# A change to a kernel

A Trainium2 kernel in Tile for eight cores. Each change is traced through the code before it is run; then its result is given, and at the end why.

## The inputs

From the reference program:

~~~python
D_MODEL = 2048
BATCH = 1
SEQ = 256
DEPTH = 1
N_META = 16
HEAD_DIM = 64
RWKV_HEADS = 16
RWKV_WIDTH = RWKV_HEADS * HEAD_DIM
FOX_HEADS = 16
FOX_WIDTH = FOX_HEADS * HEAD_DIM
DECAY_LORA = 96
AAA_LORA = 96
GATE_LORA = 256
D_FF = -(-8 * D_MODEL // (3 * 256)) * 256
Q_BLOCK = 128
RMS_EPS = 1e-6
GN_EPS = 64e-5
ATTN_SCALE = HEAD_DIM ** -0.5
RWKV_SPLITS = (RWKV_WIDTH, 2 * RWKV_WIDTH, 3 * RWKV_WIDTH,
               3 * RWKV_WIDTH + DECAY_LORA, 3 * RWKV_WIDTH + DECAY_LORA + AAA_LORA)
RWKV_COLS = 3 * RWKV_WIDTH + DECAY_LORA + AAA_LORA + GATE_LORA
FOX_SPLITS = (FOX_WIDTH, 2 * FOX_WIDTH, 3 * FOX_WIDTH)
FOX_COLS = 3 * FOX_WIDTH + FOX_HEADS
N_IN = RWKV_COLS + FOX_COLS + 2 * D_MODEL
kernel_name = 'hybrid_rwkv7_fox_meta_gated_block'
F32 = jnp.float32
_drawn_inputs = setup_float32
def setup_float32(seed: int = 0) -> dict:
    key = jax.random.key(0)
    ks = jax.random.split(key, 24)
    nrm = lambda k, shape, scale: jax.random.normal(k, shape, F32) * scale
    Dp = DEPTH
    return {
        'x': nrm(ks[0], (BATCH, SEQ, D_MODEL), 1.0),
        'meta_tokens': nrm(ks[1], (N_META, D_MODEL), 1.0),
        'norm1_g': 1.0 + nrm(ks[2], (Dp, D_MODEL), 0.05),
        'w_in': nrm(ks[3], (Dp, D_MODEL, N_IN), D_MODEL ** -0.5),
        'rwkv_mu': jax.random.uniform(ks[4], (Dp, RWKV_COLS), F32, 0.0, 1.0),
        'rwkv_w0': jax.random.uniform(ks[5], (Dp, RWKV_WIDTH), F32, -5.0, -1.0),
        'rwkv_w2': nrm(ks[6], (Dp, DECAY_LORA, RWKV_WIDTH), 0.5 * DECAY_LORA ** -0.5),
        'rwkv_a0': nrm(ks[7], (Dp, RWKV_WIDTH), 0.1),
        'rwkv_a2': nrm(ks[8], (Dp, AAA_LORA, RWKV_WIDTH), 0.5 * AAA_LORA ** -0.5),
        'rwkv_g2': nrm(ks[9], (Dp, GATE_LORA, RWKV_WIDTH), GATE_LORA ** -0.5),
        'rwkv_k_k': 0.85 + nrm(ks[10], (Dp, RWKV_WIDTH), 0.05),
        'rwkv_k_a': 1.0 + nrm(ks[11], (Dp, RWKV_WIDTH), 0.05),
        'rwkv_r_k': nrm(ks[12], (Dp, RWKV_HEADS, HEAD_DIM), 0.1),
        'rwkv_gn_w': 1.0 + nrm(ks[13], (Dp, RWKV_WIDTH), 0.05),
        'rwkv_gn_b': nrm(ks[14], (Dp, RWKV_WIDTH), 0.01),
        'fox_q_norm_g': 1.0 + nrm(ks[15], (Dp, HEAD_DIM), 0.05),
        'fox_k_norm_g': 1.0 + nrm(ks[16], (Dp, HEAD_DIM), 0.05),
        'fox_f_bias': jax.random.uniform(ks[17], (Dp, FOX_HEADS), F32, 1.0, 4.0),
        'w_branch_a': nrm(ks[18], (Dp, RWKV_WIDTH, D_MODEL), RWKV_WIDTH ** -0.5),
        'w_branch_b': nrm(ks[19], (Dp, FOX_WIDTH, D_MODEL), FOX_WIDTH ** -0.5),
        'w_o': nrm(ks[20], (Dp, D_MODEL, D_MODEL), D_MODEL ** -0.5),
        'norm2_g': 1.0 + nrm(ks[21], (Dp, D_MODEL), 0.05),
        'w_gate_up': nrm(ks[22], (Dp, D_MODEL, 2 * D_FF), D_MODEL ** -0.5),
        'w_down': nrm(ks[23], (Dp, D_FF, D_MODEL), D_FF ** -0.5),
    }
def setup_float32(seed=0):
    import zlib
    import numpy as np
    out = dict(_drawn_inputs(seed))
    spreads = {}
    factors = {'rwkv_w2': 6.449,
     'rwkv_a0': 4.238,
     'rwkv_k_k': 21.54,
     'rwkv_k_a': 3.464,
     'rwkv_gn_w': 3.502,
     'rwkv_gn_b': 28.693,
     'fox_q_norm_g': 7.979,
     'fox_k_norm_g': 5.95}
    for name, (base, spread) in spreads.items():
        noise = np.random.default_rng([zlib.crc32(name.encode()), seed]).standard_normal(out[name].shape)
        drawn = base * np.exp(spread * noise) if base else spread * noise
        out[name] = __import__('jax').numpy.asarray(drawn.astype(out[name].dtype))
    for name, factor in factors.items():
        out[name] = (out[name] * factor).astype(out[name].dtype)
    return out
def setup_inputs():
    return {k: jnp.asarray(v).astype(jnp.bfloat16) for k, v in setup_float32(0).items()}
~~~

## The kernel

This version passes the check below. Parts that the changes do not touch are left out, as marked.

~~~python
import ml_dtypes
import numpy as np
import concourse.bass as bass
from concourse import mybir
BF = mybir.dt.bfloat16
HF = mybir.dt.float16
F32 = mybir.dt.float32
ACT = mybir.ActivationFunctionType
ALU = mybir.AluOpType
AX = mybir.AxisListType
GROUPS = [list(range(8))]
ALL = ("core_a", "core_b", "hbm")
D = 2048
L = 272
KD = 16
DFF = 5632
FH = 704
C_R, C_K, C_V, C_LORA = 0, 1024, 2048, 3072
C_FQ, C_FK, C_FV, C_F, C_G = 3520, 4544, 5568, 6592, 6608
EXPC = float(np.exp(-0.5)) * 0.5
SEG = [(0, 16, 0), (16, 128, 17), (144, 128, 146)]
def input_shard_spec():
    return {
        "rwkv_w0": (None, ALL), "rwkv_w2": (None, None, ALL), "rwkv_a0": (None, ALL),
        "rwkv_a2": (None, None, ALL), "rwkv_g2": (None, None, ALL), "rwkv_k_k": (None, ALL),
        "rwkv_k_a": (None, ALL), "rwkv_r_k": (None, ALL, None), "rwkv_gn_w": (None, ALL),
        "rwkv_gn_b": (None, ALL), "w_branch_a": (None, None, ALL), "w_branch_b": (None, None, ALL),
        "w_o": (None, None, ALL), "norm2_g": (None, ALL), "w_down": (None, None, ALL),
        "x": (None, ALL, None),
    }
# ... lines 31 to 45 left out
def kernel(tc, ins, outs):
    nc = tc.nc
    pid = nc.partition_id()
    win = ins["w_in"]
    ctab = nc.inline_tensor(_consts().astype(ml_dtypes.bfloat16), name="ctab")
    sel = np.zeros((8, 128, 2, 128), np.float32)
    for c in range(8):
# ... lines 53 to 57 left out
    with ExitStack() as es:
# ... lines 59 to 64 left out
        def T(name, shape, dt=BF):
            return sb.tile(shape, dt, name=name)
        TP = T
        def PZ(shape=(128, 272), dt=F32):
            return psz.tile(list(shape), dt, name="z")
        def PW(shape=(128, 512), dt=F32):
            return psw.tile(list(shape), dt, name="w")
        def PM(shape=(128, 512), dt=F32):
            return psm.tile(list(shape), dt, name="m")
        def PT(shape=(128, 512), dt=F32):
            return pst.tile(list(shape), dt, name="t")
        mm = nc.tensor.matmul
        V, A, G = nc.vector, nc.scalar, nc.gpsimd
        LNEXP, TANH = "natural_log_exp_and_others", "exp_and_others"
# ... lines 79 to 81 left out
        def nosync(i, before):
            tc.add_manual_dep(i.ins, before.ins.name, mybir.DependencyInfo(
                mybir.DependencyClass.NoSync, mybir.DependencyReason.DATA), reason="table order")
        def rsqrt(out, in_, scale=1.0, eps=None, behind=None):
            n = in_.shape[0]
            if eps is None:
                ln = A.activation(out, in_, ACT.Ln, scale=scale)
            else:
                ln = A.activation(out, in_, ACT.Ln, scale=scale, bias=epst[0:n, eps:eps + 1])
            if behind is not None:
                nosync(ln, behind)
            return A.activation(out, out, ACT.Exp, scale=-0.5)
        e2 = tc.sbuf_pool(name="e2", bufs=1)
        e2_ = e2.__enter__()
        def T2(name, shape, dt=BF):
            return e2_.tile(shape, dt, name=name)
        wt = {n: T2(n, [128, KD, c]) for n, c in [("w_lora", 80), ("w_k", 128), ("w_r", 128), ("w_v", 128), ("w_fq", 128),
                                                  ("w_fk", 128), ("w_fv", 128), ("w_ga", 256), ("w_gb", 256)]}
        xT = T2("xT", [128, KD, L])
        wp = tc.sbuf_pool(name="wkv", bufs=1, reuse_waits="tile")
        wp_ = wp.__enter__()
        def T(name, shape, dt=BF):
            return wp_.tile(shape, dt, name=name)
        def after(dma, trig):
            tc.add_manual_dep(dma.ins, trig.ins.name, mybir.DependencyInfo(
                mybir.DependencyClass.Sync, mybir.DependencyReason.SCHED_ONLY), reason="send first")
        es.enter_context(tc.manual_schedule(engines={mybir.EngineType.SP, mybir.EngineType.PE}))
        front = tc.manual_schedule(engines={mybir.EngineType.Activation, mybir.EngineType.DVE})
        front.__enter__()
        def warm(n):
            p = PM((128, 256))
            for i in range(n):
                mm(p[:], ident, cb[:, 0:256], start=True, stop=True)
        xs, xm = T("xs", [128, 512]), T("xm", [128, 256])
        vecg = T("vecg", [16, 128])
        cb = TP("cb", [128, 13 * 128])
        nc.sync.dma_start(out=xs[:], in_=ins["x"][0, :, :].rearrange("t (q f) -> (t q) f", q=4))
        nc.scalar.dma_start(out=cb[:, 0:4 * 128], in_=ctab[:, 0:4 * 128])
        nc.scalar.dma_start(out=vecg[:], in_=ins["norm1_g"][0, :].rearrange("(k p) -> k p", p=128))
        nc.scalar.dma_start(out=xm[:], in_=ins["meta_tokens"].rearrange("t (q f) -> (t q) f", q=8))
        A.preload_act_table_set(LNEXP)
        (ident, bd4, bd8, bd1, bdm, cen, neg, up_s, up_i, lo_d, up_d, lo_n,
         ones) = [cb[:, 128 * j:128 * (j + 1)] for j in range(13)]
        def wload(name, c0, n, k0=0, k1=KD):
            t = wt[name]
            d = nc.sync.dma_start(out=t[:, k0:k1, :], in_=win[0, :, bass.ds(c0, n)].rearrange("(k p) m -> p k m", p=128)[:, k0:k1, :])
            return t, d
        vecA, vecB, vec = T("vecA", [4, 128]), T("vecB", [5, 128]), T("vec", [7, 128])
        V.memset(vecA[:], 0.0)
        V.memset(vecB[:], 0.0)
        V.memset(vec[:], 0.0)
        mu = ins["rwkv_mu"]
        lp7 = pid % 7
        w_lora = wt["w_lora"]
        nc.sync.dma_start(out=w_lora[:, :, 0:64], in_=win[0, :, bass.ds(lp7 * 64 + C_LORA, 64)].rearrange("(k p) m -> p k m", p=128))
        nc.sync.dma_start(out=w_lora[:, :, 64:80], in_=win[0, :, C_F:C_F + 16].rearrange("(k p) m -> p k m", p=128))
        nc.sync.dma_start(out=cb[:, 4 * 128:], in_=ctab[:, 4 * 128:])
        nc.sync.dma_start(out=vecA[0:3, :], in_=mu[0, 0:3072].rearrange("(j c) -> j c", j=3)[:, bass.ds(pid * 128, 128)])
        nc.sync.dma_start(out=vecA[3:4, 0:64], in_=mu[0:1, bass.ds(lp7 * 64 + 3072, 64)])
        def vload(j, n):
            t, r = (vecB, j - 3) if j < 7 else (vec, j - 7)
            nc.sync.dma_start(out=t[r:r + 1, :], in_=ins[n][0:1, :])
        vload(3, "rwkv_w0")
        vload(4, "rwkv_a0")
        vload(5, "rwkv_k_k")
        vload(6, "rwkv_k_a")
        nc.sync.dma_start(out=vecB[4:5, 64:80], in_=ins["fox_f_bias"][0:1, :])
        w2, a2, g2 = T("w2", [64, 2, 128]), T("a2", [64, 2, 128]), T("g2", [128, 2, 128])
        for t in (w2, a2):
# ... lines 151 to 157 left out
        V.memset(kpd[:], 0.0)
        dd = T("dd", [128, 275], F32)
        G.memset(dd[:], 0.0)
        chl = TP("chl", [128, L])
        G.memset(chl[:], 0.0)
        xA = TP("xA", [128, 8, 512])
        loA = TP("loA", [64, 8, L])
        yaA, ybA = TP("yaA", [128, 8, 256]), TP("ybA", [128, 8, 256])
        h2A = TP("h2A", [128, 2, 8, 256])
        xoc = TP("xoc", [32, 8, 256])
        ssA = TP("ssA", [8, 256], F32)
        mgA = [xA[:].rearrange("p r f -> p (r f)")[:, 2048 * b:2048 * b + 2048].rearrange("p (r f) -> p r f", r=8) for b in range(2)]
        col = tc.collective(replica_groups=GROUPS, shared_outs=[t[:] for t in [xA, loA, xoc, yaA, ybA, h2A, ssA]], sems=10)
        cc = col.__enter__()
        sems = iter(cc.sems)
        def gather(out, in_, pattern="R p f -> S p R f"):
            s = next(sems)
            inc = cc.remote_dma_broadcast_einops(out, in_, remote_sem=s, repeat=pattern)
            t = cc.last_trigger
            cc.wait_inc(s, inc, acquire=[out])
            return t
        bdf = T("bdf", [128, 2, 128], F32)
        V.tensor_copy(bdf[:].rearrange("p a b -> p (a b)"), cb[:, 128:384])
        ss = T("ss", [128, 2], F32)
        junk = T("junk", [128, 512])
        junk2 = T("junk2", [128, 256])
        rs = T("rs", [128, 2], F32)
        mine = T("mine", [128, KD, 32])
        g1x = T("g1x", [128, KD, 32], F32)
        rsb = T("rsb", [128, 32], F32)
        pxt = PW((128, 4, 32, 4), BF)
        for j in range(4):
            nc.tensor.transpose(pxt[:, j, :, :].rearrange("p t q -> p (t q)"), xs[:, 128 * j:128 * j + 128], ident)
        V.scalar_tensor_tensor(junk[:], xs[:], 1.0, xs[:], ALU.mult, ALU.mult, accum_out=ss[:, 0:1])
        g1 = T("g1", [128, 16], F32)
        pg1 = PT((128, 16), BF)
        nc.tensor.transpose(pg1[:], vecg[:], ident[0:16, 0:16])
        V.tensor_copy(g1[:], pg1[:])
        gq = g1x[:].rearrange("p (q j) t -> p j t q", q=4)
        gq4 = g1[:].rearrange("p (q j o) -> p j o q", j=4, o=1)
        for j in (0, 2):
            V.tensor_tensor(gq[:, j:j + 2], pxt[:, j:j + 2], gq4[:, j:j + 2].to_broadcast([128, 2, 32, 4]), ALU.mult)
        A.activation(junk2[:], xm[:], ACT.Square, accum_out=ss[:, 1:2])
        pss_ = PW((128, 32))
        mm(pss_[:], ss[:, 0:1].to_broadcast([128, 128]), bdf[:, 0, 0:128:4], start=True, stop=True)
        rsqrt(rsb[:], pss_[:], 1.0, 0)
        mine_i = V.tensor_tensor(mine[:], g1x[:], rsb[:].rearrange("p (o t) -> p o t", o=1).to_broadcast([128, KD, 32]), ALU.mult)
        pss_ = PW((128, 1))
        mm(pss_[:], bdf[:, 1, :], ss[:, 1:2], start=True, stop=True)
        rsqrt(rs[:, 1:2], pss_[:], 1.0, 0)
        warm(6)
        xmn = T("xmn", [128, 256])
        A.preload_act_table_set(TANH)
        V.tensor_scalar(xmn[:], xm[:], rs[:, 1:2], None, ALU.mult)
        gather(xA[:], mine[:].rearrange("p k t -> p (k t)"))
        pxm = PW((128, 2, 16, 8), BF)
        for j in range(2):
            lt = nc.tensor.transpose(pxm[:, j, :, :].rearrange("p t q -> p (t q)"), xmn[:, 128 * j:128 * j + 128], ident)
        V.tensor_copy(idh[:], ident)
        V.tensor_tensor(xT[:, :, 0:16].rearrange("p (q j) t -> p j t q", q=8), pxm[:],
                        g1[:].rearrange("p (q j o) -> p j o q", j=2, o=1).to_broadcast([128, 2, 16, 8]), ALU.mult)
        warm(18)
        for i in range(8):
            o_ = xT[:, 2 * i:2 * i + 2, 16:272].rearrange("p k (r t) -> p k r t", r=8)
            i_ = xA[:].rearrange("p r (k t) -> p k r t", t=32)[:, 2 * i:2 * i + 2, :, :]
            if i in (2, 5):
                A.activation(o_, i_, ACT.Copy)
            else:
                V.tensor_copy(o_, i_)
        w_k, d = wload("w_k", pid * 128 + C_K, 128)
        after(d, mine_i)
        nc.sync.dma_start(out=w2[:, 0, :], in_=ins["rwkv_w2"][0, 0:64, :])
        nc.sync.dma_start(out=w2[0:32, 1, :], in_=ins["rwkv_w2"][0, 64:96, :])
        nc.sync.dma_start(out=a2[32:64, 0, :], in_=ins["rwkv_a2"][0, 0:32, :])
        nc.sync.dma_start(out=a2[:, 1, :], in_=ins["rwkv_a2"][0, 32:96, :])
        w_r, _ = wload("w_r", pid * 128 + C_R, 128, 0, 8)
        def proj(w, c0, m, t0=0, t1=L):
            p = PZ((m, t1 - t0))
            for k in range(KD):
                mm(p[:], w[:, k, c0:c0 + m], xT[:, k, t0:t1], start=(k == 0), stop=(k == KD - 1))
            return p
        def shifted(name, w, c0, m, j, out=None, p=None, dve=False):
            p = (proj(w, c0, m) if p is None else p)[0:m, :]
            t = T(name, [m, L], F32)
            if dve:
                V.tensor_scalar(t[:], p[:], om[0:m, j:j + 1], None, ALU.mult)
            else:
                A.activation(t[:], p[:], ACT.Copy, scale=om[0:m, j:j + 1])
            o_ = t if out is None else out
            fin_i = V.scalar_tensor_tensor(o_[:, 1:L], p[:, 0:L - 1], svA[0:m, j:j + 1], t[:, 1:L], ALU.mult, ALU.add)
            if out is not None:
                G.tensor_copy(out[:, 0:1], t[:, 0:1])
                return fin_i
            return t
        zlb = T("zlb", [64, L])
        plf = PZ((80, L))
        for k in range(KD):
            mm(plf[:], w_lora[:, k, :], xT[:, k, :], start=(k == 0), stop=(k == KD - 1))
            if k == 9:
                pvA = PT((128, 4), BF)
                nc.tensor.transpose(pvA[:], vecA[:], ident[0:4, 0:4])
                svA = T("svA", [128, 4], F32)
                V.tensor_copy(svA[:], pvA[:])
                om = T("om", [128, 4], F32)
                om_i = V.tensor_scalar(om[:], svA[:], -1.0, 1.0, ALU.mult, ALU.add)
        zl_i = shifted("zl", w_lora, 0, 64, 3, zlb, plf)
        gather(loA[:], zlb[:])
        fs = slice(64, 80)
        fraw, fa = T("fraw", [128, L], F32), T("fa", [128, L], F32)
        fmin = fraw
        V.tensor_copy(fraw[fs, :], plf[64:80, :])
        w_r, d = wload("w_r", pid * 128 + C_R, 128, 8, KD)
        after(d, zl_i)
        w_v, d = wload("w_v", pid * 128 + C_V, 128)
        nc.sync.dma_start(out=vec[5:6, 0:64], in_=ins["fox_q_norm_g"][0:1, :])
        nc.sync.dma_start(out=vec[6:7, 0:64], in_=ins["fox_k_norm_g"][0:1, :])
        nc.sync.dma_start(out=vec[2:3, :], in_=ins["rwkv_r_k"].rearrange("a h n -> a (h n)"))
        nc.sync.dma_start(out=vec[3:5, :], in_=ins["norm2_g"][0, :].rearrange("(k p) -> k p", p=128))
        vload(7, "rwkv_gn_w")
        vload(8, "rwkv_gn_b")
        w_fq, _ = wload("w_fq", pid * 128 + C_FQ, 128)
        xr = TP("xr", [32, 8, 256])
        nc.sync.dma_start(out=xr[:], in_=ins["x"][0, :, :].rearrange("t (r c) -> t r c", r=8))
        w_fk, _ = wload("w_fk", pid * 128 + C_FK, 128)
        nc.sync.dma_start(out=g2[:], in_=ins["rwkv_g2"][0].rearrange("(r p) m -> p r m", p=128))
        w_fv, _ = wload("w_fv", pid * 128 + C_FV, 128)
        selt = TP("selt", [128, 2, 128])
        nc.sync.dma_start(out=selt[:], in_=seltab[bass.ds(pid, 1), :, :].rearrange("a p (h q) -> (a p) h q", h=2))
        w_ga, _ = wload("w_ga", pid * 256 + C_G, 256)
        w_gb, _ = wload("w_gb", pid * 256 + C_G + 2048, 256)
        wb = TP("wb", [128, 8, 256])
        nc.sync.dma_start(out=wb[:], in_=ins["w_branch_b"][0].rearrange("(k p) m -> p k m", p=128))
        wa = TP("wa", [128, 8, 256])
        nc.sync.dma_start(out=wa[:], in_=ins["w_branch_a"][0].rearrange("(k p) m -> p k m", p=128))
        wo = TP("wo", [128, KD, 256])
        nc.sync.dma_start(out=wo[:], in_=ins["w_o"][0].rearrange("(k p) m -> p k m", p=128))
        pk = proj(w_k, 0, 128)
        pvB = PT((128, 5), BF)
        nc.tensor.transpose(pvB[:], vecB[:], ident[0:5, 0:5])
        sv = TP("sv", [128, 16], F32)
        V.tensor_copy(sv[:, 3:7], pvB[:, 0:4])
        V.tensor_copy(sv[:, 14:15], pvB[:, 4:5])
        hv = T("hv", [128, 16], F32)
        V.tensor_scalar(hv[:, 3:7], sv[:, 3:7], 0.5, None, ALU.mult)
        V.tensor_scalar(hv[:, 7:8], sv[:, 5:6], -1.0, None, ALU.mult)
        zk = shifted("zk", w_k, 0, 128, 1, p=pk)
        def S(j, p0=0, p1=128):
            return sv[p0:p1, j:j + 1]
        omka = T("omka", [128, 1], F32)
        V.tensor_scalar(omka[:], S(6), -0.5, 1.0, ALU.mult, ALU.add)
        tw, tg = T("tw", [64, 2, L]), g1x[:].rearrange("p (a k) t -> p a (k t)", a=2)
        A.activation(tw[:], loA[:, 0:2, :], ACT.Tanh)
        sq = T("sq", [128, L])
        A.activation(sq[:], zk[:], ACT.Square, scale=S(5))
        pr = PZ((128, L))
        rn = T("rn", [128, L], F32)
        for k in range(KD):
            mm(pr[:], w_r[:, k, :], xT[:, k, :], start=(k == 0), stop=(k == KD - 1))
            if k == 7:
                pu = PW((128, L))
                for i in range(2):
                    mm(pu[:], w2[:, i, :], tw[:, i, :], start=(i == 0), stop=(i == 1))
                pa = PW((128, L))
                for i in range(2):
                    mm(pa[:], a2[:, i, :], loA[:, 1 + i, :], start=(i == 0), stop=(i == 1))
                pn = PW((128, L))
                mm(pn[:], bd1, sq[:], start=True, stop=True)
                V.tensor_scalar(rn[:], pn[:], 1e-24, None, ALU.max)
        sd = T("sd", [128, L], F32)
        A.activation(sd[:], pu[:], ACT.Tanh, scale=0.5, bias=hv[:, 3:4])
        sa = T("sa", [128, L], F32)
        A.activation(sa[:], pa[:], ACT.Tanh, scale=0.5, bias=hv[:, 4:5])
        pre6 = A.preload_act_table_set(LNEXP)
        zr = T("zr", [128, L], F32)
        A.activation(zr[:], pr[:], ACT.Copy, scale=om[:, 0:1])
        A.activation(rn[:], rn[:], ACT.Ln)
        V.tensor_scalar(dd[:, 1:17], sd[:, 0:16], 1.0, None, ALU.add)
        V.tensor_scalar(dd[:, 17:275].rearrange("p (c t) -> p c t", c=2)[:, :, 1:129],
                        sd[:, 16:272].rearrange("p (c t) -> p c t", c=2), 1.0, None, ALU.add)
        cum = T("cum", [128, 275], F32)
        V.tensor_tensor_scan(cum[:], rstm[:], dd[:], 0.0, ALU.mult, ALU.add)
        ag = T("ag", [128, L], F32)
        V.tensor_scalar(ag[:], sa[:], 0.5, 0.5, ALU.mult, ALU.add)
        c3 = cum[:, 17:275].rearrange("p (c t) -> p c t", c=2)
        cumr = T("cumr", [128, 275], F32)
        G.tensor_copy(cumr[:, 0:17], cum[:, 0:17])
        V.tensor_tensor(cumr[:, 17:275].rearrange("p (c t) -> p c t", c=2), c3,
                        c3[:, :, 64:65].to_broadcast([128, 2, 129]), ALU.subtract)
        G.tensor_tensor(ag[:], zk[:], ag[:], ALU.mult)
        V.scalar_tensor_tensor(zr[:, 1:L], pr[:, 0:L - 1], svA[:, 0:1], zr[:, 1:L], ALU.mult, ALU.add)
        Ep, Em = T("Ep", [128, 275], F32), T("Em", [128, 275], F32)
        A.activation(Ep[:], cumr[:], ACT.Exp, scale=-EXPC)
        A.activation(rn[:], rn[:], ACT.Exp, scale=-0.5)
        em_i = A.activation(Em[:], cumr[:], ACT.Exp, scale=EXPC)
        def E3(e, off):
            return e[:, 17:275].rearrange("p (c t) -> p c t", c=2)[:, :, off:off + 128]
        def X3(x, p=slice(0, 128)):
            return x[p, 16:272].rearrange("p (c t) -> p c t", c=2)
        arc, arm = T("arc", [128, 2, 2, 128]), T("arm", [128, 16])
        bt, kt = T("bt", [128, 272]), T("kt", [128, 272])
        kf, kb, zE, zEm = T("kf", [128, L], F32), T("kb", [128, L], F32), sd[:, 0:256].rearrange("p (c t) -> p c t", c=2), T("zEm", [128, 16], F32)
        G.tensor_tensor(arc[:, :, 1, :], X3(zr), E3(Ep, 1), ALU.mult)
        V.scalar_tensor_tensor(zE, X3(zk), hv[:, 7:8], E3(Ep, 0), ALU.mult, ALU.mult)
        for c, c0 in ((0, 0), (1, 144)):
            c1 = 144 + 128 * c
            V.scalar_tensor_tensor(kb[:, c0:c1], ag[:, c0:c1], S(5), rn[:, c0:c1], ALU.mult, ALU.mult)
            V.tensor_tensor(arc[:, c, 0, :], zE[:, c, :], rn[:, c1 - 128:c1], ALU.mult)
            bt_i = V.tensor_tensor(bt[:, c1 - 128:c1], kb[:, c1 - 128:c1], E3(Em, 1)[:, c, :], ALU.mult)
        warm(3)
        zv = T("zv", [128, L], F32)
        zvb = T("zvb", [128, L])
        fac = T("fac", [128, L], F32)
        A.activation(fac[:], sa[:], ACT.Identity, scale=hv[:, 6:7], bias=omka[:])
        G.tensor_tensor(kf[:], zk[:], fac[:], ALU.mult)
        G.tensor_tensor(X3(kt), X3(kf), E3(Em, 1), ALU.mult)
        btm, ktm = T("btm", [128, 16]), T("ktm", [128, 16])
        G.tensor_tensor(btm[:], kb[:, 0:16], Em[:, 1:17], ALU.mult)
        G.tensor_tensor(ktm[:], kf[:, 0:16], Em[:, 1:17], ALU.mult)
        gq = T("gq", [128, 1], F32)
        front.__exit__(None, None, None)
        s_ = next(sems)
        inc = cc.remote_dma_broadcast_einops(xoc[:], xr[:], remote_sem=s_, rearrange="R P S F -> S P R F")
        cc.wait_inc(s_, inc, acquire=[xoc[:]])
        qT = T("qT", [128, 256])
        ybt = TP("ybt", [128, 256])
# ... lines 383 to 386 left out
        def filler():
            def piece(w, c0, t0=0, t1=L):
                p = PZ((128, t1 - t0))
                for k in range(KD):
                    mm(p[:], w[:, k, c0:c0 + 128], xT[:, k, t0:t1], start=(k == 0), stop=(k == KD - 1))
                    yield p
            def squares(p):
                n = p.shape[1]
                s = wk.tile([128, L], BF, name="fsq")
                A.activation(s[:, 0:n], p[:], ACT.Square)
                c = wk.tile([128, L], F32, name="fpc")
                V.tensor_copy(c[:, 0:n], p[:])
                return s[:, 0:n], c
            def rstd(s):
                n = s.shape[1]
                pm = PZ((128, n))
                mm(pm[:], bdm, s, start=True, stop=True)
                r = wk.tile([128, L], F32, name="frs")
                marks["ln"] = rsqrt(r[:, 0:n], pm[:], 1.0, 0, pre6)
                return r
# ... lines 407 to 422 left out
            tv = zv
            nosync(A.activation(tv[:], p[:], ACT.Copy, scale=om[:, 2:3]), em_i)
            nosync(A.activation(zvb[:, 0:1], p[:, 0:1], ACT.Copy, scale=om[:, 2:3]), em_i)
            nosync(V.scalar_tensor_tensor(zvb[:, 1:L], p[:, 0:L - 1], svA[:, 2:3], tv[:, 1:L], ALU.mult, ALU.add), marks["late"])
            yield "stop"
            for p in piece(w_fq, 0, 16):
# ... lines 429 to 442 left out
            for h in range(2):
                ph = slice(64 * h, 64 * h + 64)
                V.scalar_tensor_tensor(kpd[ph, h, :], ck[ph, :], S(13, 64 * h, 64 * h + 64), r[ph, :], ALU.mult, ALU.mult)
            yield from fv_
            fb = sv[64:80, 14:15]
            nosync(A.activation(fa[fs, :], fraw[fs, :], ACT.Abs, bias=fb), marks["late"])
            nosync(G.tensor_scalar(fmin[fs, :], fraw[fs, :], fb, 0.0, ALU.add, ALU.min), marks["late"])
            A.activation(fa[fs, :], fa[fs, :], ACT.Exp, scale=-1.0)
            A.activation(fa[fs, :], fa[fs, :], ACT.Ln, bias=1.0)
            G.tensor_tensor(fmin[fs, :], fmin[fs, :], fa[fs, :], ALU.subtract)
            cc_ = fa
            V.tensor_tensor_scan(cc_[fs, :], rstm[fs, 1:2].to_broadcast([16, L]), fmin[fs, :], 0.0, ALU.mult, ALU.add)
            G.tensor_copy(chl[fs, :], cc_[fs, :])
            G.tensor_tensor(chl[96:112, :], cc_[fs, :], chl[fs, :], ALU.subtract)
            def gate(i, b=None):
                w = (w_ga, w_gb)[i // 2]
                ts = slice(0, 256) if b is None else slice(128 * b, 128 * b + 128)
                for p in piece(w, 128 * (i % 2), 16 + ts.start, 16 + ts.stop):
                    yield
                if "tanh" in marks:
                    tc.keep_in_program_order(A.activation(th[:, i, ts], p[:], ACT.Tanh, scale=0.5))
                else:
                    (V.tensor_copy if i % 2 else A.copy)(gz[:, i, ts], p[:])
                    marks["gz"].append((i, ts))
            pe = {}
            def scores(h, b):
                nk = 144 + 128 * b
                p = (PM if b else PT)((128, L))
                mm(p[:, 0:nk], qT[:, 128 * b:128 * b + 128], kpd[:, h, 0:nk], start=True, stop=False)
                mm(p[:, 0:nk], selt[:, h, :], chl[:, 0:nk], start=False, stop=False)
                mm(p[:, nk - 128:nk], ident, neg, start=False, stop=True)
                nmx, sm = T(f"nmx{h}{b}", [128, 1], F32), T(f"sm{h}{b}", [128, 1], F32)
                V.tensor_reduce(nmx[:], p[:, 0:nk], AX.X, ALU.max, negate=True)
                pe[h, b] = T(f"pe{h}{b}", [128, L])
                A.activation(pe[h, b][:, 0:nk], p[:, 0:nk], ACT.Exp, bias=nmx[:], accum_out=sm[:])
                V.reciprocal(sm[:], sm[:])
                V.tensor_scalar(pe[h, b][:, 0:nk], pe[h, b][:, 0:nk], sm[:], None, ALU.mult)
# ... lines 480 to 497 left out
            def apply(po, h, PTc0, PTc1, PTm):
                ph = slice(64 * h, 64 * h + 64)
                mm(po[ph, :], fvt[1][:, ph], PTc0[:], start=True, stop=False)
                mm(po[ph, 128:256], fvt[2][:, ph], PTc1[:], start=False, stop=False)
                mm(po[ph, :], fvt[0][:, ph], PTm[:], start=False, stop=True)
            def some(g, n):
                for _ in range(n):
                    if next(g, 1) == 1:
                        return
                    yield
# ... lines 508 to 537 left out
        def F(n):
            for _ in range(n):
                u = next(fill_, None)
                if isinstance(u, str):
                    return u
        def late_vectors():
            pv = PT((128, 7), BF)
            nc.tensor.transpose(pv[:], vec[:], ident[0:7, 0:7])
            A.activation(sv[:, 7:14], pv[:], ACT.Copy)
            nosync(V.tensor_copy(sv[64:128, 12:14], sv[0:64, 12:14]), marks["late"])
            V.tensor_scalar(gq[:], S(12), 0.125, None, ALU.mult)
# ... lines 549 to 551 left out
        def bcm(m):
            return m.rearrange("p (a f) -> p a f", a=1).to_broadcast([128, 2, 128])
        def half(c):
            H = (0, 1)
            def HT(n, shape=(128, 2, 128), dt=HF):
                return T(f"{n}_{c}", list(shape), dt)
# ... lines 558 to 585 left out
            def km(h):
                pK = PW((128, 2, 128))
                ph = slice(64 * h, 64 * h + 64)
                mm(pK[:].rearrange("p a t -> p (a t)"), kt[ph, sl], arc[ph, c, :, :].rearrange("p a t -> p (a t)"),
                   start=True, stop=True)
                V.tensor_tensor(KMs[c][:, h, :, :], pK[:], cb[:, 7 * 128:9 * 128].rearrange("p (m t) -> p m t", m=2), ALU.mult)
# ... lines 592 to 598 left out
            A.activation(AA4[:], p[:], ACT.Copy)
            def xstep(name, lhs, rhs, dt=HF, add=True):
                px = PW((128, 2, 128))
                for h in H:
                    mm(px[:, h, :], lhs[:, h, :], rhs[:, h, :], start=True, stop=True)
                o = HT(name, dt=dt)
                if add:
                    V.tensor_tensor(o[:], px[:], rhs[:], ALU.add)
                else:
                    V.tensor_copy(o[:], px[:])
                return o
            X2T = xstep("X2T", AA2[:, 0], X1T)
            km(1)
            RHS = HT("RHS", dt=BF)
            def tok_v():
                pt = PT((128, 2, 128), BF)
                nc.tensor.transpose(pt[:, 0, :], zvb[:, sl], ident)
                nc.tensor.transpose(pt[:, 1, :], arc[:, c, 0, :], ident)
                vt[c + 1] = T(f"vt{c + 1}", [128, 128])
                A.activation(vt[c + 1][:], pt[:, 0, :], ACT.Copy)
                A.activation(RHS[:, :, 0:64], pt[:, 1, :].rearrange("p (h d) -> p h d", h=2), ACT.Copy)
            def tok_k():
                pt = PT((128, 2, 128), BF)
                nc.tensor.transpose(pt[:, 0, :], bt[:, sl], ident)
                nc.tensor.transpose(pt[:, 1, :], kt[:, sl], ident)
                bk = T(f"bk{c}", [128, 2, 128])
                A.activation(bk[:], pt[:], ACT.Copy)
                btk[c + 1], ktk[c + 1] = bk[:, 0, :], bk[:, 1, :]
# ... lines 627 to 648 left out
            MM = HT("MM", (128, 2, 2, 128))
            A.activation(MM[:], p[:], ACT.Copy)
            R = xstep("R0", X4T, RHS, BF, False)
# ... lines 652 to 660 left out
            R = xstep("R1", MM[:, 1], R, BF)
# ... lines 662 to 669 left out
            R = xstep("R2", M2[:, 1], R, BF)
# ... lines 671 to 674 left out
        def meta():
            H = (0, 1)
            yield
            A1T, A1, XT = [T("m" + n, [16, 2, 16], HF) for n in ("A1T", "A1", "X1T")]
            AKT, RHS = T("mAKT", [16, 2, 16]), T("mRHS", [16, 2, 64])
            def b16(m):
                return m[0:16, 0:16].rearrange("p (a f) -> p a f", a=1).to_broadcast([16, 2, 16])
            for h in H:
                p = (PT if h else PM)((16, 3, 16))
                ph = slice(64 * h, 64 * h + 64)
                mm(p[:, 0, :], btm[ph, :], arm[ph, :], start=True, stop=True)
                mm(p[:, 1, :], arm[ph, :], btm[ph, :], start=True, stop=True)
                mm(p[:, 2, :], ktm[ph, :], arm[ph, :], start=True, stop=True)
                V.tensor_tensor(A1T[:, h, :], p[:, 0, :], up_s[0:16, 0:16], ALU.mult)
                V.tensor_tensor(A1[:, h, :], p[:, 1, :], lo_d[0:16, 0:16], ALU.mult)
                V.tensor_tensor(AKT[:, h, :], p[:, 2, :], up_s[0:16, 0:16], ALU.mult)
            V.tensor_tensor(XT[:], A1T[:], b16(idh[:]), ALU.add)
            yield
            m3 = T("m3", [16, 3, 128])
            pt = PT((16, 3, 128), BF)
            for i, src in enumerate((zvb, btm, ktm)):
                nc.tensor.transpose(pt[:, i, :], src[:, 0:16], ident)
            A.activation(m3[:], pt[:], ACT.Copy)
            vt[0], btk[0], ktk[0] = m3[:, 0, :], m3[:, 1, :], m3[:, 2, :]
            a, aT = A1, A1T
            for lev in range(4):
                p = PM((16, 3, 2, 16))
                if lev:
                    for h in H:
                        mm(p[:, 2, h, :], a[:, h, :], XT[:, h, :], start=True, stop=True)
                if lev < 3:
                    for h in H:
                        mm(p[:, 0, h, :], aT[:, h, :], a[:, h, :], start=True, stop=True)
                        mm(p[:, 1, h, :], a[:, h, :], aT[:, h, :], start=True, stop=True)
                    n = T(f"mAA{lev}", [16, 2, 2, 16], HF)
                    V.tensor_copy(n[:], p[:, 0:2])
                    a, aT = n[:, 0], n[:, 1]
                if lev:
                    n = T(f"mX{lev}", [16, 2, 16], HF)
                    V.tensor_tensor(n[:], p[:, 2], XT[:], ALU.add)
                    XT = n
                if lev == 2:
                    pR = PW((16, 2, 64))
                    for h in H:
                        mm(pR[:, h, :], AKT[:, h, :], vt[0][:, 64 * h:64 * h + 64], start=True, stop=True)
                    A.activation(RHS[:], pR[:], ACT.Copy)
                yield
            p = PM((16, 2, 64))
            for h in H:
                mm(p[:, h, :], XT[:, h, :], RHS[:, h, :], start=True, stop=True)
            A.activation(Rm[:], p[:], ACT.Copy)
            yield
        def terms():
            rk = T("rk", [128, 256])
            G.tensor_tensor(rk[:], zr[:, 16:], kf[:, 16:], ALU.mult)
            G.tensor_scalar(rk[:], rk[:], S(9), None, ALU.mult)
            pgs = T("pgs", [128, 256], F32)
            bon = T("bon", [128, 256], F32)
            pgw = T("pgw", [128, 256], F32)
            out_terms.extend([bon, pgw])
            yield
            for i in range(2):
                tc.keep_in_program_order(A.activation(tg[64 * i:64 * i + 64, :, :], loA[:, 3 + i:7:2, 16:], ACT.Exp, scale=-1.0))
                yield
            A.activation(tg, tg, ACT.Ln, bias=1.0)
            yield
            tgb = T("tgb", [128, 2, 256])
            A.activation(tgb[:], tg, ACT.Exp, scale=-1.0)
            yield
            pg = PT((128, 256))
            for i in range(2):
                mm(pg[:], g2[:, i, :], tgb[:, i, :], start=(i == 0), stop=(i == 1))
            A.activation(pgs[:], pg[:], ACT.Copy)
            yield
            pb = PT((128, 256))
            mm(pb[:], bd1, rk[:], start=True, stop=True)
            A.activation(bon[:], pb[:], ACT.Copy)
            G.tensor_tensor(bon[:], bon[:], zvb[:, 16:], ALU.mult)
            G.tensor_scalar(bon[:], bon[:], S(8), None, ALU.add)
            G.tensor_tensor(bon[:], bon[:], pgs[:], ALU.mult)
            G.tensor_scalar(pgw[:], pgs[:], S(7), None, ALU.mult)
        out_terms = []
        F(9)
        gens = [half(0), half(1), meta(), terms()]
        next(gens[0])
        F(3)
        next(gens[1])
        F(5)
        F(4)
        next(gens[2])
        next(gens[3])
        fills = [4, 4, 0, 0]
        while gens:
            keep = []
            for g, n in zip(gens, fills):
                if next(g, 1) is None:
                    F(n)
                    keep.append((g, n))
            gens, fills = [k[0] for k in keep], [k[1] for k in keep]
        bon, pgw = out_terms
        PH = [slice(0, 64), slice(64, 128)]
        esc = T("esc", [128, 2], F32)
        nosync(V.tensor_tensor(esc[:, 0:1], Ep[:, 16:17], Em[:, 17:18], ALU.mult), marks["late"])
        nosync(V.tensor_tensor(esc[:, 1:2], Ep[:, 145:146], Em[:, 146:147], ALU.mult), marks["late"])
        id2 = TP("id2", [32, 32])
        V.tensor_scalar(id2[:], ident[0:32, 0:32], 2.0, None, ALU.mult)
        S0 = [T("S00", [128, 64]), T("S01", [128, 64])]
        ya = TP("ya", [128, 256])
        GT = T("GT", [128, 64])
        Q = T("Q", [128, 2, 128])
        def qmix(c):
            pQ = PW((128, 128))
            for h, ph in enumerate(PH):
                mm(pQ[ph, :], R3[c][:, h, 0:64], RBTs[c][:, h, :], start=True, stop=True)
            V.tensor_tensor(Q[:, c, :], pQ[:], arc[:, c, 1, :], ALU.add)
        def outs_(c):
            cs = slice(128 * c, 128 * c + 128)
            pY = PW((128, 128))
            for h, ph in enumerate(PH):
# ... lines 794 to 803 left out
            sqy = T(f"sqy{c}", [128, 128])
            A.activation(sqy[:], pc[:], ACT.Square)
            cpg = T(f"cpg{c}", [128, 128], F32)
            V.tensor_tensor(cpg[:], pc[:], pgw[:, cs], ALU.mult)
# ... lines 808 to 812 left out
            V.tensor_tensor(cpg[:], cpg[:], rgn[:], ALU.mult)
            marks["ya"] = V.tensor_tensor(ya[:, cs], cpg[:], bon[:, cs], ALU.add)
            yield
        pG = PW((128, 64))
        for h, ph in enumerate(PH):
            mm(pG[ph, :], R3[0][:, h, 0:64], btk[1][:, ph], start=True, stop=True)
        for h, ph in enumerate(PH):
            V.tensor_tensor(GT[ph, :], pG[ph, :], ident[ph, ph], ALU.add)
        pS = PW((128, 64))
        for h, ph in enumerate(PH):
# ... lines 823 to 846 left out
        rgn_i, ya_i = marks["rgn"], marks["ya"]
        gather(yaA[:], ya[:])
        while "fox" not in marks:
            F(1)
        yb_i = marks["yb"]
        gather(ybA[:], ybt[:])
        pre = tc.keep_in_program_order(A.preload_act_table_set(TANH))
        nosync(pre, rgn_i)
        nosync(pre, marks["ln"])
        marks["tanh"] = True
        for i, ts in marks["gz"]:
            tc.keep_in_program_order(A.activation(th[:, i, ts], gz[:, i, ts], ACT.Tanh, scale=0.5))
        while F(1) != "g3":
            pass
# ... lines 861 to 863 left out
        def TL(name, shape, dt=BF):
            return lp.tile(shape, dt, name=name)
        T = TL
        wg = [TL(f"wg{i}", [128, 4, 640]) for i in range(4)]
        wgu6 = TL("wgu6", [128, KD, 128])
        hdA = [TL(f"hdA{i}", [128, 8, 256]) for i in range(5)] + [TL("hdA5", [128, 8, 256])]
        fin0 = TL("fin0", [128, 8, 256])
# ... lines 871 to 877 left out
        for w, off in ((wg, 0), (wu, DFF)):
            for i in range(4):
                for a, b in ([(0, 4)] if off == 0 or i < 3 else [(0, 2), (2, 4)]):
                    late.append((w[i][:, a:b], gu[:, 4 * i + a:4 * i + b, bass.ds(pid * FH + off, 640)]))
        late.append((wgu6[:, :, 0:64], gu[:, :, bass.ds(pid * FH + 640, 64)]))
        late.append((wgu6[:, :, 64:128], gu[:, :, bass.ds(pid * FH + DFF + 640, 64)]))
        for i in range(5):
            late.append((wd[:, i, :, :], dn[128 * i:128 * i + 128]))
# ... lines 886 to 889 left out
        def flow(n, trig=None):
            for _ in range(n):
                o_, i_ = next(late)
                d = nc.sync.dma_start(out=o_, in_=i_)
                if trig is not None:
                    after(d, trig)
                    trig = None
                if len(hist) >= 2:
                    after(d, hist[-2])
                hist.append(d)
# ... lines 900 to 904 left out
        TB = [slice(0, 128), slice(128, 256)]
        tt_ = {}
        def branch(i, b):
            w, y = ((wa, yaA), (wb, ybA))[i // 2]
            p = PW((128, 2, 128))
            for m in range(2):
                for k in range(8):
                    mm(p[:, m, :], w[:, k, 128 * m:128 * m + 128], y[:, k, TB[b]], start=(k == 0), stop=(k == 7))
            tt_[i, b] = T(f"t{i}{b}", [128, 2, 128], F32)
            V.scalar_tensor_tensor(tt_[i, b][:], th[:, i:i + 2, TB[b]], 1.0, p[:], ALU.add, ALU.mult)
        def merge(b):
            mg_i = V.tensor_tensor(mg[b][:], tt_[0, b][:], tt_[2, b][:], ALU.add)
            if b:
                flow(1, mg_i)
            gather(mgA[b], mg[b][:].rearrange("p m t -> p (m t)"))
# ... lines 920 to 953 left out
        def sumsq(b):
            for m in range(2):
                mm(pss[:, TB[b]], ones[:, 0:1], sq2[:, m, TB[b]], start=(m == 0), stop=(m == 1))
        def residual(b):
            for m in range(2):
                nc.tensor.transpose(pht[:, b, 128 * m:128 * m + 128], h2[:, m, TB[b]], idf[:])
# ... lines 960 to 964 left out
        def ffn_mm(p, w, c0, b):
            for k in range(KD):
                wk_ = w[k // 4][:, k % 4, c0:c0 + 128] if w is not wgu6 else w[:, k, c0:c0 + 128]
                o_, i_ = (p[:].rearrange("p (b t) -> p b t", b=2), hb[:, k // 2, k % 2]) if b is None else (p[:, TB[b]], hb[:, k // 2, k % 2, b])
                mm(o_, wk_, i_, start=(k == 0), stop=(k == KD - 1))
        def act_hidden(hd, pgt, pup, m, u0):
            g = wk.tile([128, 256], F32, name="gg")
            u = wk.tile([128, 256], F32, name="uu")
            t = wk.tile([128, 256], F32, name="tt")
            V.tensor_tensor(g[0:m, :], pgt, rst2[0:m, :], ALU.mult)
            A.activation(t[0:m, :], g[0:m, :], ACT.Tanh, scale=0.5)
            V.tensor_tensor(u[0:m, :], pup, rst2[u0:u0 + m, :], ALU.mult)
            V.scalar_tensor_tensor(t[0:m, :], t[0:m, :], 1.0, g[0:m, :], ALU.add, ALU.mult)
            V.tensor_tensor(hd, t[0:m, :], u[0:m, :], ALU.mult)
# ... lines 979 to 1004 left out
        sems = iter(cc.sems)
        ORD = (0, 1, 2, 3, 5, 4)
# ... lines 1007 to 1023 left out
        def down(b, c0, c1):
            po = PW((128, c1 - c0))
            for i in ORD:
                for r in range(8 if i < 5 else 4):
                    w, h = (wd[:, i, r, c0:c1], hdA[i][:, r]) if i < 5 else (wd6[:, r, c0:c1], hdA[i][:, 2 * r])
                    mm(po[:], h[:, TB[b]], w, start=(i == 0 and r == 0), stop=(i == 4 and r == 7))
            ob = T(f"ob{b}{c0}", [128, c1 - c0])
            V.scalar_tensor_tensor(ob[:], po[:], 0.5, h2t[:, b, c0:c1], ALU.mult, ALU.add)
            gather(fin[b][:, :, c0:c1], ob[:])
# ... lines 1033 to 1037 left out
~~~

## The check

Each version is built for the chip and then run in the instruction-level simulator with its race detector on. The run must end, and the outputs must be finite and agree with the reference within bounds. A version can fail by a data race, a semaphore race, a deadlock, NaN or inf, wrong values, a read of memory that it has not written, or a refusal by the build. The simulator fills memory that was never written with NaN and refuses most reads of bytes that still belong to an earlier tile. Tile gives a tile its slot at its first write; tiles of one tag take their slots in the order in which the code first writes them, while other ready work may be reordered; a deadlock over slots is found when the kernel is built.

## Change 1, to the kernel above

~~~diff
--- before.py
+++ after.py
@@ -135,7 +135,7 @@
         w_lora = wt["w_lora"]
         nc.sync.dma_start(out=w_lora[:, :, 0:64], in_=win[0, :, bass.ds(lp7 * 64 + C_LORA, 64)].rearrange("(k p) m -> p k m", p=128))
         nc.sync.dma_start(out=w_lora[:, :, 64:80], in_=win[0, :, C_F:C_F + 16].rearrange("(k p) m -> p k m", p=128))
-        nc.sync.dma_start(out=cb[:, 4 * 128:], in_=ctab[:, 4 * 128:])
+        wload("w_k", pid * 128 + C_K, 128, 0, 4)
         nc.sync.dma_start(out=vecA[0:3, :], in_=mu[0, 0:3072].rearrange("(j c) -> j c", j=3)[:, bass.ds(pid * 128, 128)])
         nc.sync.dma_start(out=vecA[3:4, 0:64], in_=mu[0:1, bass.ds(lp7 * 64 + 3072, 64)])
         def vload(j, n):
@@ -167,7 +167,7 @@
         xoc = TP("xoc", [32, 8, 256])
         ssA = TP("ssA", [8, 256], F32)
         mgA = [xA[:].rearrange("p r f -> p (r f)")[:, 2048 * b:2048 * b + 2048].rearrange("p (r f) -> p r f", r=8) for b in range(2)]
-        col = tc.collective(replica_groups=GROUPS, shared_outs=[t[:] for t in [xA, loA, xoc, yaA, ybA, h2A, ssA]], sems=10)
+        col = tc.collective(replica_groups=GROUPS, shared_outs=[t[:] for t in [xA, loA, xoc, yaA, ybA, h2A, ssA]], sems=11)
         cc = col.__enter__()
         sems = iter(cc.sems)
         def gather(out, in_, pattern="R p f -> S p R f"):
@@ -201,7 +201,10 @@
         pss_ = PW((128, 32))
         mm(pss_[:], ss[:, 0:1].to_broadcast([128, 128]), bdf[:, 0, 0:128:4], start=True, stop=True)
         rsqrt(rsb[:], pss_[:], 1.0, 0)
-        mine_i = V.tensor_tensor(mine[:], g1x[:], rsb[:].rearrange("p (o t) -> p o t", o=1).to_broadcast([128, KD, 32]), ALU.mult)
+        for j in range(2):
+            ks = slice(8 * j, 8 * j + 8)
+            mine_i = V.tensor_tensor(mine[:, ks], g1x[:, ks], rsb[:].rearrange("p (o t) -> p o t", o=1).to_broadcast([128, 8, 32]), ALU.mult)
+            gather(xA[:, :, 256 * j:256 * j + 256], mine[:, ks].rearrange("p k t -> p (k t)"))
         pss_ = PW((128, 1))
         mm(pss_[:], bdf[:, 1, :], ss[:, 1:2], start=True, stop=True)
         rsqrt(rs[:, 1:2], pss_[:], 1.0, 0)
@@ -209,14 +212,13 @@
         xmn = T("xmn", [128, 256])
         A.preload_act_table_set(TANH)
         V.tensor_scalar(xmn[:], xm[:], rs[:, 1:2], None, ALU.mult)
-        gather(xA[:], mine[:].rearrange("p k t -> p (k t)"))
         pxm = PW((128, 2, 16, 8), BF)
         for j in range(2):
             lt = nc.tensor.transpose(pxm[:, j, :, :].rearrange("p t q -> p (t q)"), xmn[:, 128 * j:128 * j + 128], ident)
         V.tensor_copy(idh[:], ident)
         V.tensor_tensor(xT[:, :, 0:16].rearrange("p (q j) t -> p j t q", q=8), pxm[:],
                         g1[:].rearrange("p (q j o) -> p j o q", j=2, o=1).to_broadcast([128, 2, 16, 8]), ALU.mult)
-        warm(18)
+        warm(10)
         for i in range(8):
             o_ = xT[:, 2 * i:2 * i + 2, 16:272].rearrange("p k (r t) -> p k r t", r=8)
             i_ = xA[:].rearrange("p r (k t) -> p k r t", t=32)[:, 2 * i:2 * i + 2, :, :]
@@ -224,13 +226,13 @@
                 A.activation(o_, i_, ACT.Copy)
             else:
                 V.tensor_copy(o_, i_)
-        w_k, d = wload("w_k", pid * 128 + C_K, 128)
+        w_k, d = wload("w_k", pid * 128 + C_K, 128, 4, KD)
         after(d, mine_i)
         nc.sync.dma_start(out=w2[:, 0, :], in_=ins["rwkv_w2"][0, 0:64, :])
         nc.sync.dma_start(out=w2[0:32, 1, :], in_=ins["rwkv_w2"][0, 64:96, :])
         nc.sync.dma_start(out=a2[32:64, 0, :], in_=ins["rwkv_a2"][0, 0:32, :])
         nc.sync.dma_start(out=a2[:, 1, :], in_=ins["rwkv_a2"][0, 32:96, :])
-        w_r, _ = wload("w_r", pid * 128 + C_R, 128, 0, 8)
+        w_r, _ = wload("w_r", pid * 128 + C_R, 128, 0, 4)
         def proj(w, c0, m, t0=0, t1=L):
             p = PZ((m, t1 - t0))
             for k in range(KD):
@@ -266,7 +268,7 @@
         fraw, fa = T("fraw", [128, L], F32), T("fa", [128, L], F32)
         fmin = fraw
         V.tensor_copy(fraw[fs, :], plf[64:80, :])
-        w_r, d = wload("w_r", pid * 128 + C_R, 128, 8, KD)
+        w_r, d = wload("w_r", pid * 128 + C_R, 128, 4, KD)
         after(d, zl_i)
         w_v, d = wload("w_v", pid * 128 + C_V, 128)
         nc.sync.dma_start(out=vec[5:6, 0:64], in_=ins["fox_q_norm_g"][0:1, :])
@@ -275,9 +277,12 @@
         nc.sync.dma_start(out=vec[3:5, :], in_=ins["norm2_g"][0, :].rearrange("(k p) -> k p", p=128))
         vload(7, "rwkv_gn_w")
         vload(8, "rwkv_gn_b")
+        nc.sync.dma_start(out=cb[:, 7 * 128:12 * 128], in_=ctab[:, 7 * 128:12 * 128])
         w_fq, _ = wload("w_fq", pid * 128 + C_FQ, 128)
         xr = TP("xr", [32, 8, 256])
         nc.sync.dma_start(out=xr[:], in_=ins["x"][0, :, :].rearrange("t (r c) -> t r c", r=8))
+        nc.sync.dma_start(out=cb[:, 4 * 128:7 * 128], in_=ctab[:, 4 * 128:7 * 128])
+        nc.sync.dma_start(out=cb[:, 12 * 128:], in_=ctab[:, 12 * 128:])
         w_fk, _ = wload("w_fk", pid * 128 + C_FK, 128)
         nc.sync.dma_start(out=g2[:], in_=ins["rwkv_g2"][0].rearrange("(r p) m -> p r m", p=128))
         w_fv, _ = wload("w_fv", pid * 128 + C_FV, 128)
@@ -300,20 +305,19 @@
         hv = T("hv", [128, 16], F32)
         V.tensor_scalar(hv[:, 3:7], sv[:, 3:7], 0.5, None, ALU.mult)
         V.tensor_scalar(hv[:, 7:8], sv[:, 5:6], -1.0, None, ALU.mult)
-        zk = shifted("zk", w_k, 0, 128, 1, p=pk)
         def S(j, p0=0, p1=128):
             return sv[p0:p1, j:j + 1]
         omka = T("omka", [128, 1], F32)
         V.tensor_scalar(omka[:], S(6), -0.5, 1.0, ALU.mult, ALU.add)
         tw, tg = T("tw", [64, 2, L]), g1x[:].rearrange("p (a k) t -> p a (k t)", a=2)
         A.activation(tw[:], loA[:, 0:2, :], ACT.Tanh)
+        zk = shifted("zk", w_k, 0, 128, 1, p=pk)
         sq = T("sq", [128, L])
-        A.activation(sq[:], zk[:], ACT.Square, scale=S(5))
         pr = PZ((128, L))
         rn = T("rn", [128, L], F32)
         for k in range(KD):
             mm(pr[:], w_r[:, k, :], xT[:, k, :], start=(k == 0), stop=(k == KD - 1))
-            if k == 7:
+            if k == 3:
                 pu = PW((128, L))
                 for i in range(2):
                     mm(pu[:], w2[:, i, :], tw[:, i, :], start=(i == 0), stop=(i == 1))
@@ -322,33 +326,33 @@
                     mm(pa[:], a2[:, i, :], loA[:, 1 + i, :], start=(i == 0), stop=(i == 1))
                 pn = PW((128, L))
                 mm(pn[:], bd1, sq[:], start=True, stop=True)
-                V.tensor_scalar(rn[:], pn[:], 1e-24, None, ALU.max)
         sd = T("sd", [128, L], F32)
         A.activation(sd[:], pu[:], ACT.Tanh, scale=0.5, bias=hv[:, 3:4])
+        A.activation(sq[:], zk[:], ACT.Square, scale=S(5))
         sa = T("sa", [128, L], F32)
         A.activation(sa[:], pa[:], ACT.Tanh, scale=0.5, bias=hv[:, 4:5])
         pre6 = A.preload_act_table_set(LNEXP)
-        zr = T("zr", [128, L], F32)
-        A.activation(zr[:], pr[:], ACT.Copy, scale=om[:, 0:1])
-        A.activation(rn[:], rn[:], ACT.Ln)
         V.tensor_scalar(dd[:, 1:17], sd[:, 0:16], 1.0, None, ALU.add)
         V.tensor_scalar(dd[:, 17:275].rearrange("p (c t) -> p c t", c=2)[:, :, 1:129],
                         sd[:, 16:272].rearrange("p (c t) -> p c t", c=2), 1.0, None, ALU.add)
         cum = T("cum", [128, 275], F32)
         V.tensor_tensor_scan(cum[:], rstm[:], dd[:], 0.0, ALU.mult, ALU.add)
-        ag = T("ag", [128, L], F32)
-        V.tensor_scalar(ag[:], sa[:], 0.5, 0.5, ALU.mult, ALU.add)
+        V.tensor_scalar(rn[:], pn[:], 1e-24, None, ALU.max)
+        A.activation(rn[:], rn[:], ACT.Ln)
         c3 = cum[:, 17:275].rearrange("p (c t) -> p c t", c=2)
         cumr = T("cumr", [128, 275], F32)
         G.tensor_copy(cumr[:, 0:17], cum[:, 0:17])
         V.tensor_tensor(cumr[:, 17:275].rearrange("p (c t) -> p c t", c=2), c3,
                         c3[:, :, 64:65].to_broadcast([128, 2, 129]), ALU.subtract)
+        ag = T("ag", [128, L], F32)
+        V.tensor_scalar(ag[:], sa[:], 0.5, 0.5, ALU.mult, ALU.add)
         G.tensor_tensor(ag[:], zk[:], ag[:], ALU.mult)
-        V.scalar_tensor_tensor(zr[:, 1:L], pr[:, 0:L - 1], svA[:, 0:1], zr[:, 1:L], ALU.mult, ALU.add)
         Ep, Em = T("Ep", [128, 275], F32), T("Em", [128, 275], F32)
         A.activation(Ep[:], cumr[:], ACT.Exp, scale=-EXPC)
         A.activation(rn[:], rn[:], ACT.Exp, scale=-0.5)
         em_i = A.activation(Em[:], cumr[:], ACT.Exp, scale=EXPC)
+        zr = T("zr", [128, L], F32)
+        A.activation(zr[:], pr[:], ACT.Copy, scale=om[:, 0:1])
         def E3(e, off):
             return e[:, 17:275].rearrange("p (c t) -> p c t", c=2)[:, :, off:off + 128]
         def X3(x, p=slice(0, 128)):
@@ -356,13 +360,16 @@
         arc, arm = T("arc", [128, 2, 2, 128]), T("arm", [128, 16])
         bt, kt = T("bt", [128, 272]), T("kt", [128, 272])
         kf, kb, zE, zEm = T("kf", [128, L], F32), T("kb", [128, L], F32), sd[:, 0:256].rearrange("p (c t) -> p c t", c=2), T("zEm", [128, 16], F32)
-        G.tensor_tensor(arc[:, :, 1, :], X3(zr), E3(Ep, 1), ALU.mult)
         V.scalar_tensor_tensor(zE, X3(zk), hv[:, 7:8], E3(Ep, 0), ALU.mult, ALU.mult)
         for c, c0 in ((0, 0), (1, 144)):
             c1 = 144 + 128 * c
             V.scalar_tensor_tensor(kb[:, c0:c1], ag[:, c0:c1], S(5), rn[:, c0:c1], ALU.mult, ALU.mult)
             V.tensor_tensor(arc[:, c, 0, :], zE[:, c, :], rn[:, c1 - 128:c1], ALU.mult)
             bt_i = V.tensor_tensor(bt[:, c1 - 128:c1], kb[:, c1 - 128:c1], E3(Em, 1)[:, c, :], ALU.mult)
+            if c == 0:
+                V.scalar_tensor_tensor(zr[:, 1:L], pr[:, 0:L - 1], svA[:, 0:1], zr[:, 1:L], ALU.mult, ALU.add)
+                for e in range(2):
+                    G.tensor_tensor(arc[:, e, 1, :], zr[:, 16 + 128 * e:144 + 128 * e], E3(Ep, 1)[:, e, :], ALU.mult)
         warm(3)
         zv = T("zv", [128, L], F32)
         zvb = T("zvb", [128, L])
@@ -754,13 +761,11 @@
             G.tensor_tensor(bon[:], bon[:], pgs[:], ALU.mult)
             G.tensor_scalar(pgw[:], pgs[:], S(7), None, ALU.mult)
         out_terms = []
-        F(9)
         gens = [half(0), half(1), meta(), terms()]
         next(gens[0])
-        F(3)
+        F(4)
         next(gens[1])
-        F(5)
-        F(4)
+        F(13)
         next(gens[2])
         next(gens[3])
         fills = [4, 4, 0, 0]
~~~

### Trace

1. The diff in order, without judgement.
 - Constants: the load of `cb[:, 4 * 128:]` leaves its early place on the sync queue, and k-slices 0 to 3 of `w_k` load there instead.
 - Collective: `sems=10` becomes `sems=11`.
 - `mine` is made in two halves of 8 k-slices, each with its own gather into half of each rank's 512 columns of `xA`; the single gather goes. `warm(18)` becomes `warm(10)`.
 - `w_k` then loads slices 4 to 15; `w_r` splits at 4 instead of 8.
 - The `cb` blocks return as three loads: 7 to 11, 4 to 6, and 12.
 - `zk = shifted(...)` moves below the Tanh that writes `tw`. The Square that writes `sq` leaves its place above the `pr` loop and returns below it, after the Tanh into `sd`.
 - The low-rank matmuls move from `k == 7` to `k == 3`; the `max` from `pn` into `rn`, and `ag`, `zr` and the `arc` products, move later.
 - The filler calls become 0, 4 and 13 in place of 9, 3 and 5+4.

2. Constants. Does any reader of `cb` now come before its load? The first load covers columns 0 to 511, blocks 0 to 3: `ident`, `bd4`, `bd8`, `bd1`. `bdf` copies `cb[:, 128:384]`, blocks 1 and 2. `warm` reads `ident` and `cb[:, 0:256]`. `mm(pn[:], bd1, sq[:], ...)` reads block 3. The three new loads cover 7·128 to 12·128, 4·128 to 7·128, and 12·128 to 13·128, so all nine remaining blocks are written once. The printed readers of `neg`, `up_s`, `lo_d`, `bdm` and `ones` are traced later than the three loads. Tile's dependency tracking waits on each. This is closed by the block arithmetic.

3. Weights. `w_k` slices 0:4 and 4:16 tile 0:16. `w_r` 0:4 and 4:16 do the same. `wload` is defined above its new use. `proj(w_k, ...)` and the `pr` loop come after both halves in program order, so every slice has a writer. `after(d, mine_i)` now names the second half of `mine`, which exists when it is used.

4. The split gather. Shapes: `mine[:, ks]` is [128, 8, 32], flattened to 256 columns; the destination is `xA[:, :, 0:256]`, then `xA[:, :, 256:512]`. In the old layout k·32+t filled 512 columns, so k = 0..7 occupies 0 to 255 and k = 8..15 occupies 256 to 511. The reading loop at i = 0 takes k 0,1; at i = 3 takes k 6,7; at i = 4 takes k 8,9 from the second half; at i = 7 takes k 14,15. Every column has a writer. Each gather draws its own semaphore from `next(sems)` and does its own `wait_inc` with `acquire=[out]`. One more gather needs one more semaphore, and 11 replaces 10. No increment of one half can meet the wait of the other. The DVE products have SBUF operands of matching [128, 8, 32] shape, including the broadcast `rsb`.

5. The `zk` and `tw` swap. `shifted("zk", ...)` uses `om`, `svA` and `pk`, all written above its new line. `tw` reads `loA`, whose wait precedes it. Nothing between the old and the new place reads `zk` except the removed Square. This is clean for `zk` itself.

6. Now the `sq` chain. Who writes `sq` before its first read? After the change the text runs:
 - `sq = T("sq", [128, L])`, a fresh tile of the pool `wkv`; this line writes nothing.
 - `pr = PZ((128, L))`, `rn = T(...)`, and the loop over k.
 - At k = 0, 1, 2 only `mm(pr[:], w_r[:, k, :], xT[:, k, :], ...)` is traced.
 - At k = 3 the branch traces the two `pu` matmuls, the two `pa` matmuls, then `pn = PW((128, L))` and `mm(pn[:], bd1, sq[:], start=True, stop=True)`.
 - At k = 4 to 15 only `pr` matmuls follow; the last has `stop=True`.
 - Then `A.activation(sd[:], pu[:], ACT.Tanh, ...)`, and only then `A.activation(sq[:], zk[:], ACT.Square, scale=S(5))`.

 So the matmul into `pn` is traced while no instruction has written `sq`. Could another name write those bytes? `T` at this point is `wp_.tile`, and the printed code gives no view or alias of `sq`; its only printed writer is that Square.

7. Could the scheduler place the Square first? Dependencies follow access history in trace order. With the read first, the only edge between the two is a write-after-read one: the Square waits for the matmul, not the reverse. PE is also under `manual_schedule`, with the matmul placed in its stream before the remaining `pr` matmuls, and ACT's order in the front region is manual as well. Nothing makes the matmul wait for data that does not yet exist. In the earlier version the Square stood directly above `pr = PZ(...)`, so the read-after-write edge existed; moving the line removed it.

8. What does the read meet? A tile takes its slot at its first write, so at the matmul `sq` has no written contents: either it has no place yet, or its bytes are unwritten or an earlier tile's. The simulator refuses bytes still belonging to an earlier tile and fills others with NaN. The consumer chain would be `V.tensor_scalar(rn[:], pn[:], 1e-24, None, ALU.max)`, then Ln and Exp into `rn`, then `kb` and `arc`, all further on than the faulty read itself.

9. Remaining places, briefly.
 - Moving the `max` below the scan leaves `pn` in its PSUM slot a little longer; PW's slot count is in lines not shown, and `max` precedes the next printed `PW` request.
 - `zr` is written in full by its Copy before the `scalar_tensor_tensor` rewrites 1:L, and the two `arc[:, e, 1, :]` products read columns 16:144 and 144:272, matching `X3`.
 - The Copy for `zr` now falls after the LNEXP preload; the Trainium skill, under the ScalarE activation tables, says that cheap functions such as copy are in every set.
 - `F(9)` going to zero before `next(gens[0])` could matter for `zvb`, which `tok_v` reads, but the yields of `half` and much of `filler` are left out, so this cannot be decided here.

10. Weighing. The gathers, the semaphore count and the constant loads close on arithmetic. The read of `sq` at k = 3 precedes its only writer on every schedule, since no edge can reverse it. It is met before any numerical effect downstream. The forecast is a refused read of memory that nothing has written. The possible filler shift ranks below it as undecided.

Verdict before the run: it reads memory that it has not written, or goes out of bounds (chance of passing: 3 in 100).

### Result

The version read memory that it had not written, or went out of bounds.

~~~text
concourse.bass_interp.WorkerFailure: Worker process crashed during simulation: 1 (exit code 1), 5 (exit code 1), 7 (exit code 1), 8 (exit code 1)
Worker 1 raised RuntimeError: Attempt to read data for sbuf tensor sq_362 (id: 65) accessed memory that's uninitialized
(The other workers' errors are in this exception's `raised`, and on stderr.)
~~~

## Trying a fix

Step 6 of the trace already found this fault: the message's `sq_362` is the tile `sq`, and the read is the one by `mm(pn[:], bd1, sq[:], ...)` at `k == 3`. Placing that matmul after the moved Square restores the dependency and keeps the change's ACT order.

~~~diff
--- before.py
+++ after.py
@@ -325,9 +325,9 @@
                 for i in range(2):
                     mm(pa[:], a2[:, i, :], loA[:, 1 + i, :], start=(i == 0), stop=(i == 1))
-                pn = PW((128, L))
-                mm(pn[:], bd1, sq[:], start=True, stop=True)
         sd = T("sd", [128, L], F32)
         A.activation(sd[:], pu[:], ACT.Tanh, scale=0.5, bias=hv[:, 3:4])
         A.activation(sq[:], zk[:], ACT.Square, scale=S(5))
+        pn = PW((128, L))
+        mm(pn[:], bd1, sq[:], start=True, stop=True)
         sa = T("sa", [128, L], F32)
         A.activation(sa[:], pa[:], ACT.Tanh, scale=0.5, bias=hv[:, 4:5])
~~~

The Square now writes all of `sq` before the matmul is traced, and the `max` still follows `pn`. PE finishes the `pr` group, ACT reaches the Square after `pu`, and no wait points back, so no cycle arises. The order of `PW` requests stays `pu`, `pa`, `pn`. The remaining risk is a hidden fault in the split gather or in the shifted filler, whose left-out lines cannot be counted; the calls 4 and 13 still sum to the former 9, 3 and 5. Chance of passing: 86 in 100.

The patched version passed the check.

The pass confirms that `sq` was the fault and that no second one in the change fails this check; the patched version was not run on a chip. One count in the try is wrong: the former filler calls were 9, 3, 5 and 4, which sum to 21, while 4 and 13 sum to 17, so four units are no longer drawn before the `while gens:` loop. The patch cures: the matmul reads the squares. It gives up the place of `mm(pn[:], ...)` inside the `pr` loop, so PE issues it after all `pr` matmuls. Putting the Square back above `pr = PZ((128, L))` is another place to mend.

## Why change 1 failed

Tile derives dependencies from access history in program order, so a read is ordered after a write only if the write is traced first. Before the change, the Square's line above the loop protected the read. The rule rests on Tile's tracking and the code's order. A chip would be harmed too (not run): the matmul would take stale SBUF bytes, and `rn`, `kb` and `arc` would be wrong.

The trace in hindsight. Step 6 decided it, with the missing edge from step 7 and the refused read from step 8. Two asides are false, though neither bears on the verdict: step 5 puts the removed Square between the old and new places of `zk`, but it stood below the new place; step 9 says that the Copy for `zr` "now" falls after the LNEXP preload, but it stood after `pre6` before the change too. Step 9 left the filler shift and PW's slot count undecided because their lines are left out; the patched version keeps the filler calls and the late `max` and passes, so they do not fail the check, though its `pn` is requested later than in the failing version. Step 8 left open two cases for the bytes of `sq`; the message settles them as uninitialized memory.

To carry over. When a change moves a write down or a read up, check that the write is still traced before every read that needs it; for a read in a branch of a loop, find the trip on which the branch runs. Tile makes no read wait for a write that comes later in program order.
